# A change to a kernel

A Trainium2 kernel in Tile. Each change is traced through the code before it is run; then its result is given, and at the end why.

## The inputs

From the reference program:

~~~python
D_MODEL = 1024
BATCH = 1
SEQ = 256
DEPTH = 2
N_MIXERS = 2
HEAD_DIM = 128
GDN_HEADS = D_MODEL // HEAD_DIM
GDN_CONV = 4
GDN_CHUNK = 64
NSA_Q_HEADS = D_MODEL // HEAD_DIM
NSA_KV_HEADS = NSA_Q_HEADS // 4
CMP_LEN = 32
CMP_STRIDE = 16
SLC_BLOCK = 64
SLC_TOPK = 16
WINDOW = 512
NSA_Q_BLOCK = 64
MEM_TOKENS = 256
MEM_HEADS = 4
NUM_BUCKETS = 32
MAX_DISTANCE = 128
D_FF = ((8 * D_MODEL // 3 + 255) // 256) * 256
FFN_CONV = 3
MEM_WIDTH = MEM_HEADS * HEAD_DIM
MIX_WIDTH = D_MODEL + MEM_WIDTH
GDN_COLS = 4 * GDN_HEADS * HEAD_DIM + 2 * GDN_HEADS
NSA_KV_WIDTH = NSA_KV_HEADS * HEAD_DIM
NSA_COLS = NSA_Q_HEADS * HEAD_DIM + 6 * NSA_KV_WIDTH + 3 * NSA_Q_HEADS
N_GDN = (DEPTH + 1) // 2
N_NSA = DEPTH // 2
EPS = 1e-6
GRID_W = 64
CTX_LEN = 256
HEAD_DIM_2 = 64
ATTN_WIDTH = D_MODEL // 2
N_Q_HEADS = ATTN_WIDTH // HEAD_DIM_2
N_KV_HEADS = 2
Q_GROUP = N_Q_HEADS // N_KV_HEADS
KV_WIDTH = N_KV_HEADS * HEAD_DIM_2
ATTN_SCALE = HEAD_DIM_2 ** -0.5
Q_BLOCK = 128
N_MOD = 9
def setup_inputs(seed=0):
    out = dict(first_inputs(seed))
    for name, value in second_inputs(seed + 1).items():
        if name != "x":
            out[name + "_2"] = value
    return out
def setup_inputs(seed=0):
    import zlib
    import numpy as np
    out = dict(_drawn_inputs(seed))
    spreads = {}
    factors = {'norm_mix_w': 3.047,
     'norm_ffn_w': 2.767,
     'mem_norm_w': 8.0,
     'gdn_norm_w': 4.857,
     'nsa_cmp_pos_k': 8.0,
     'nsa_cmp_pos_v': 10.825,
     'ffn_conv_b': 4.04,
     'ctx_2': 5.216,
     'b_mod_2': 3.765,
     'qk_norm_g_2': 8.0,
     'pool_scale_2': 5.241,
     'v_norm_g_2': 5.536,
     'b_sp_2': 5.444,
     'rel_bias': 2.908}
    for name, (base, spread) in spreads.items():
        noise = np.random.default_rng([zlib.crc32(name.encode()), seed]).standard_normal(out[name].shape)
        drawn = base * np.exp(spread * noise) if base else spread * noise
        out[name] = __import__('jax').numpy.asarray(drawn.astype(out[name].dtype))
    for name, factor in factors.items():
        out[name] = (out[name] * factor).astype(out[name].dtype)
    return out
~~~

## The kernel

This version passes the check below. Parts that the changes do not touch are left out, as marked.

~~~python
import math
from contextlib import ExitStack
import numpy as np
import concourse.bass as bass
import concourse.tile as tile
from concourse import mybir
from concourse._compat import with_exitstack
F32 = mybir.dt.float32
F32R = mybir.dt.float32r
BF16 = mybir.dt.bfloat16
AF = mybir.ActivationFunctionType
OP = mybir.AluOpType
AX = mybir.AxisListType
P = 128
D = 1024
S = 256
# ... lines 17 to 20 left out
NEG = -1.0e30
C_ID, C_TRIU, C_FLIP, C_MASK, C_ROPE, C_POOL = 0, 128, 256, 384, 1280, 1536
C_END = C_POOL + 2048
def shape_constants():
# ... lines 25 to 38 left out
    cc = np.stack([co, co], 2).reshape(S, 64)
    ss = np.stack([-si, si], 2).reshape(S, 64)
    rope = np.stack([cc, ss], 1).reshape(2, P, 2 * 64)
    c[:, C_ROPE:C_ROPE + 256] = rope.transpose(1, 0, 2).reshape(P, 256)
    pool = np.zeros((S, 4, S), np.float32)
    for g, w in enumerate((2, 4, 8, 16)):
        lo, hi = np.clip(t - w // 2, 0, S), np.clip(t + w // 2, 0, S)
        a = ((t[:, None] >= lo[None, :]) & (t[:, None] < hi[None, :])) / (hi - lo).astype(np.float32)[None, :]
        pool[:, g] = a - np.eye(S)
    c[:, C_POOL:] = pool.reshape(2, P, 4 * S).transpose(1, 0, 2).reshape(P, 2048)
# ... lines 49 to 54 left out
    oh[b, np.arange(512)] = d >= 0
    oh[32] = d < 0
    return c, oh
def bc(ap, dim, n):
    return ap.unsqueeze(dim).to_broadcast([*ap.shape[:dim], n, *ap.shape[dim:]])
# ... lines 60 to 65 stand in the diff
    def k(self, k, sl=slice(None)):
        return self.hi[k // 4][:, k % 4, sl], self.lo[k // 4][:, k % 4, sl]
class Net:
    def __init__(self, ctx, tc, a, out):
        self.ctx, self.tc, self.nc, self.a, self.out = ctx, tc, tc.nc, a, out
        pool = lambda name, **k: ctx.enter_context(tc.tile_pool(name=name, **k))
        self.cst = pool("cst", bufs=1)
        self.wp = pool("wp", bufs=3)
        self.pg = pool("pg", bufs=20)
        self.scp = pool("scp", bufs=8)
        self.sm = pool("sm", bufs=2)
        self.mp = pool("mp", bufs=2)
        self.ps = pool("ps", bufs=8, space=bass.MemoryType.PSUM)
        self.dr = pool("dr", bufs=1, space=bass.MemoryType.DRAM)
        self.n = 0
    def page(self, name, shape=(1024,), dt=F32):
        self.n += 1
        t = self.pg.tile([P, 1024], dt, tag="pg", name=f"{name}{self.n}")
        n = int(np.prod(shape))
        return t[:, :n] if len(shape) == 1 else view(t[:, :n], shape)
    def sc(self, dt=F32):
        self.n += 1
        return self.scp.tile([P, 512], dt, tag="sc", name=f"sc{self.n}")
# ... lines 89 to 97 stand in the diff
    def constants(self):
        nc, a = self.nc, self.a
        dma = nc.sync.dma_start
        c3 = self.cst.tile([P, 384], F32, name="c3")
        dma(c3, a["cst"][:, 0:384])
        self.ident = c3[:, 0:128]
# ... lines 104 to 118 left out
        ps = self.bank()
# ... lines 120 to 138 left out
    def w(self, src, shape):
# ... lines 140 to 142 left out
        raw, hi, lo = mk("raw", F32), mk("whi", F32R), mk("wlo", F32R)
# ... lines 144 to 149 left out
        for i in range(2):
            s = slice(i * n // 2, (i + 1) * n // 2)
            self.nc.vector.tensor_tensor(lo[:, s], raw[:, s], hi[:, s].bitcast(F32), op=OP.subtract)
        return view(hi, shape), view(lo, shape)
    def split(self, hi, lo, src):
        self.nc.scalar.activation(hi, src, AF.Copy)
        self.nc.vector.tensor_tensor(lo, src, hi.bitcast(F32), op=OP.subtract)
    def mm3(self, out, l, r, start, stop):
        mm = self.nc.tensor.matmul
        mm(out, l[0], r[0], start=start, stop=False)
        mm(out, l[0], r[1], start=False, stop=False)
        mm(out, l[1], r[0], start=False, stop=stop)
    def rstd(self, ss, n, scale, tag):
        r = self.small(tag, n)
        self.nc.vector.tensor_scalar(r, ss, scale, EPS, op0=OP.mult, op1=OP.add)
        self.nc.gpsimd.tensor_tensor(r, r, self.mhalf[:, :n], op=OP.pow)
        return r
    def sumsq(self, x):
        ss = self.small("ss", 2)
        for c in range(2):
# ... lines 170 to 175 stand in the diff
        self.nc.gpsimd.tensor_tensor(r, r, self.mhalf[:, :1], op=OP.pow)
        return r
    def norm_t(self, x, t, outs, ss=None):
        nc = self.nc
        r = self.row_rstd(self.sumsq(x) if ss is None else ss)
        tok = slice(t * P, (t + 1) * P)
        xn = [self.sc() for _ in range(2)]
        nc.vector.tensor_scalar(xn[0], x[:, :512], r, None, op0=OP.mult)
        nc.scalar.activation(xn[1], x[:, 512:], AF.Copy, scale=r)
        for b in range(2):
            ps = view(self.transpose4([xn[b][:, k * P:(k + 1) * P] for k in range(4)]), (4, P))
            for gain, shift, o in outs:
                tmp = view(self.sc(), (4, P))
                g = gain[:, 4 * b:4 * b + 4]
                if b == 0:
                    nc.vector.tensor_tensor(tmp, ps, bc(g, 2, P), op=OP.mult)
                    if shift is not None:
                        nc.vector.tensor_tensor(tmp, tmp, bc(shift[:, 4 * b:4 * b + 4], 2, P), op=OP.add)
                else:
                    for k in range(4):
                        if shift is None:
                            nc.scalar.activation(tmp[:, k], ps[:, k], AF.Copy, scale=g[:, k:k + 1])
                        else:
                            nc.scalar.activation(tmp[:, k], ps[:, k], AF.Identity, scale=g[:, k:k + 1],
                                                 bias=shift[:, 4 * b + k:4 * b + k + 1])
                self.split(o.hi[b][:, :, tok], o.lo[b][:, :, tok], tmp)
    def transpose4(self, ins):
        ps = self.bank()
        for i, x in enumerate(ins):
            r, c = x.shape
            self.nc.tensor.transpose(ps[:c, i * P:i * P + r], x, self.ident[:r, :r])
        return ps
    def wcols(self, src, c0, n):
        return self.w(src[:, c0:c0 + n].rearrange("(k p) c -> p k c", p=P), [KD, n])
    def ws(self, w, h, f, out):
        sl = slice(f * P, (f + 1) * P)
        for k in range(KD):
            self.mm3(out, (w[0][:, k, sl], w[1][:, k, sl]), h.k(k), k == 0, k == KD - 1)
    def xs(self, w, h, t, out):
        sl = slice(t * P, (t + 1) * P)
# ... lines 216 to 234 left out
    def tail_rows(self, src, c0, n, h):
        nc = self.nc
        hw = (n + 512) // 2
        banks = [[self.bank() for _ in range(2)] for _ in range(2)]
        for q in range(4):
            w = self.w(src[q * 256:(q + 1) * 256, c0:c0 + 2 * hw].rearrange("(k p) c -> p k c", p=P), [2, 2 * hw])
            for t in range(2):
                for b in range(2):
                    for k in range(2):
                        self.mm3(banks[t][b][:, :hw], h.k(2 * q + k, slice(t * P, (t + 1) * P)),
                                 (w[0][:, k, b * hw:(b + 1) * hw], w[1][:, k, b * hw:(b + 1) * hw]),
                                 q == 0 and k == 0, q == 3 and k == 1)
        small = view(self.small("tail", 48, 1)[:, :2 * n], (2, n))
        qm = self.page("qm", (4, S))
        for t in range(2):
            nc.vector.tensor_copy(small[:, t], banks[t][0][:, :n])
            row = self.sc()
            nc.scalar.activation(row[:, :hw - n], banks[t][0][:, n:hw], AF.Copy, scale=P ** -0.5)
            nc.scalar.activation(row[:, hw - n:], banks[t][1][:, :hw], AF.Copy, scale=P ** -0.5)
            tp = self.transpose4([row[:, i * P:(i + 1) * P] for i in range(4)])
            nc.scalar.activation(qm[:, :, t * P:(t + 1) * P], view(tp, (4, P)), AF.Copy)
        return small, qm
    def down(self, nk, wsrc, lhs, done, streams=1):
        acc = {}
        pend = []
        def run(i, w, hs, t):
            for s in range(streams):
                if i == 0:
                    acc[s, t] = [self.bank() for _ in range(2)]
                h = hs[s][t]
                for c in range(2):
                    for k in range(2):
                        cs = slice(c * 512, (c + 1) * 512)
                        self.mm3(acc[s, t][c], (h[0][:, k], h[1][:, k]), (w[0][:, k, cs], w[1][:, k, cs]),
                                 i == 0 and k == 0, i == nk - 1 and k == 1)
        for i in range(nk):
            w = self.w(wsrc(i), [2, D])
            hs = [lhs(s, i) for s in range(streams)]
            run(i, w, hs, 0)
            if i:
                run(*pend.pop(), 1)
            pend.append((i, w, hs))
        for s in range(streams):
            done(s, 0, acc[s, 0])
        run(*pend.pop(), 1)
        for s in range(streams):
            done(s, 1, acc[s, 1])
    def rows2(self, i, wsrc):
        return wsrc[i * 256:(i + 1) * 256].rearrange("(k p) c -> p k c", p=P)
    def ffn(self, hs, w_up, w_down, done, conv=None):
        nc = self.nc
        n = len(hs)
# ... lines 287 to 302 left out
        for g in range(NFC):
            gates, vals = [None] * n, [None] * n
            for half in range(2):
# ... lines 306 to 309 left out
                for s in reversed(range(n)):
# ... lines 311 to 321 left out
                    for f in range(2):
                        tap = lambda j: self.v(cw, j * 22 + 2 * g + f, 1)
                        p_, y_ = ps[:, f * S:(f + 1) * S], y[:, f * S:(f + 1) * S]
# ... lines 325 to 333 left out
        def lhs(s, i):
            hi, lo = self.sc(F32R), self.sc(F32R)
            self.split(hi, lo, hid[s][i // 2][:, (i % 2) * 512:(i % 2 + 1) * 512])
            hi, lo = view(hi, (2, S)), view(lo, (2, S))
            return [(hi[:, :, t * P:(t + 1) * P], lo[:, :, t * P:(t + 1) * P]) for t in range(2)]
        self.down(NFC, lambda i: self.rows2(i, w_down), lhs, done, n)
    def mem_kv(self, layer):
        nc = self.nc
        h = self.cols("mem")
        for t in range(2):
            m = self.page("m")
            nc.sync.dma_start(m, self.a["mem"][0, t * P:(t + 1) * P])
            self.norm_t(m, t, [(self.v("mem_norm_w", layer * 8, 8), None, h)])
        km, vm = self.page("km", (4, S)), self.page("vm", (2, 512))
        src = self.a["mem_w_kv"][layer]
        self.feature_rows(src, 0, 512, h,
                          lambda f0, ps: nc.scalar.activation(km[:, f0:f0 + 2], view(ps, (2, S)), AF.Copy))
        self.token_rows(src, 512, h, lambda t, ps: nc.scalar.activation(vm[:, t], ps, AF.Copy))
        return km, vm
    def mem_attend(self, qm, kv):
# ... lines 354 to 375 stand in the diff
        _, a, n = s.shape
        mx, sm = self.small("mx", 8), self.small("smx", 8)
        nc.vector.tensor_reduce(mx[:, :a], s, axis=AX.X, op=OP.max, negate=True)
        p = view(self.sc(), (a, n))
        for i in range(a):
            nc.scalar.activation(p[:, i], s[:, i], AF.Exp, bias=mx[:, i:i + 1], accum_out=sm[:, i:i + 1])
        nc.vector.reciprocal(sm[:, :a], sm[:, :a])
        for i in range(a):
            nc.vector.tensor_scalar(p[:, i], p[:, i], sm[:, i:i + 1], None, op0=OP.mult)
        return p
    def gdn(self, h):
        nc, a = self.nc, self.a
        mm = nc.tensor.matmul
        tt, ts, stt = nc.vector.tensor_tensor, nc.vector.tensor_scalar, nc.vector.scalar_tensor_tensor
        src = a["gdn_w_in"][0]
        G = 4
        v2 = lambda x: view(x, (2, 8))
        blk = lambda x: view(x, (G, P))
        four = lambda x: [x[:, i * P:(i + 1) * P] for i in range(G)]
        z = [self.page("z") for _ in range(2)]
# ... lines 396 to 399 left out
        ba, qm = self.tail_rows(src, 4096, 16, h)
# ... lines 401 to 403 left out
        hv, beta, x, e, zz, q2, g, gc, egc, negc, kd, c, nk, aq = (gs[:, i * 16:(i + 1) * 16] for i in range(14))
# ... lines 405 to 408 left out
        ts(beta, beta, 1.0, None, op0=OP.add)
# ... lines 410 to 412 left out
        nc.scalar.activation(e, e, AF.Exp, scale=-1.0)
        ts(zz, e, 2.0, None, op0=OP.add)
        nc.vector.reciprocal(zz, zz)
        tt(zz, zz, e, op=OP.mult)
        tt(q2, zz, zz, op=OP.mult)
# ... lines 418 to 420 left out
        stt(e, e, 1.0, zz, op0=OP.add, op1=OP.mult)
        ts(x, x, 0.0, None, op0=OP.max)
        stt(x, e, 2.0, x, op0=OP.mult, op1=OP.add)
        stt(v2(g), v2(x), -1.0, bc(hv[:, 8:16], 1, 2), op0=OP.mult, op1=OP.mult)
        ps = self.bank()
# ... lines 426 to 428 left out
        tt(kd, ps[:, 16:32], gc, op=OP.subtract)
        nc.scalar.activation(kd, kd, AF.Exp)
        nc.scalar.activation(egc, gc, AF.Exp)
        ts(negc, egc, -1.0, None, op0=OP.mult)
        qkv = {}
        for j, nm in ((1, "k"), (0, "q"), (2, "v")):
            dst = qkv[nm] = [self.page(nm, (8, P)) for _ in range(2)]
            def conv(f0, ps, j=j, dst=dst):
                y = self.sc()
                for f in range(2):
                    tap = lambda i: self.v("gdn_conv_w", i * 24 + j * 8 + f0 + f, 1)
                    p_, y_ = ps[:, f * S:(f + 1) * S], y[:, f * S:(f + 1) * S]
                    nc.scalar.activation(y_, p_, AF.Copy, scale=tap(3))
                    for i in (2, 1, 0):
                        d = 3 - i
                        stt(y_[:, d:], p_[:, :S - d], tap(i), y_[:, d:], op0=OP.mult, op1=OP.add)
                for n in range(2):
                    nc.scalar.activation(dst[n][:, f0:f0 + 2], view(y, (2, S))[:, :, n * P:(n + 1) * P], AF.Silu)
            self.feature_rows(src, j * D, D, h, conv)
# ... lines 448 to 453 stand in the diff
        grp = lambda t, hg: t[:, hg * 512:(hg + 1) * 512]
        for n, hg in units:
            heads = range(hg * G, hg * G + G)
# ... lines 457 to 465 stand in the diff
            nc.scalar.activation(nk[:, us], nk[:, us], AF.Sqrt)
            if n == 0:
                tt(kd[:, us], kd[:, us], c[:, us], op=OP.mult)
                tt(blk(grp(KD_, hg)), blk(tk), bc(kd[:, us], 2, P), op=OP.mult)
            pd = self.transpose4([gc[:, u:u + 1].to_broadcast([P, P]) for u in range(u0, u0 + G)])
            dec = self.sc()
            for i, (d_, p_) in enumerate(zip(four(dec), four(pd))):
                ts(d_, p_, gc[:, u0 + i:u0 + i + 1], 0.0, op0=OP.subtract, op1=OP.min)
            nc.scalar.activation(dec, dec, AF.Exp)
            for i, d_ in enumerate(four(dec)):
                stt(d_, d_, c[:, u0 + i:u0 + i + 1], self.triu, op0=OP.mult, op1=OP.mult)
            for dst, other in ((LT, kT), (AT, qT)):
                ps = self.bank()
                for i, p_ in zip(heads, four(ps)):
# ... lines 480 to 488 stand in the diff
            tv = self.transpose4([vT[n][:, i] for i in heads])
# ... lines 490 to 557 stand in the diff
            tt(f, aqu, rs, op=OP.mult)
            tt(blk(o), blk(o), bc(f, 2, P), op=OP.mult)
            tt(o, o, z[n][:, hg * 512:(hg + 1) * 512], op=OP.mult)
            po = self.transpose4(four(o))
            nw = self.v("gdn_norm_w", 0, 1)
# ... lines 563 to 569 stand in the diff
        nc.vector.memset(tab[0:33, 0:8], NEG)
        nc.sync.dma_start(tab[0:32, 0:8], a["rel_bias"])
        nc.sync.dma_start(hot[:33, :512], a["onehot"])
        ps = self.bank()
        nc.tensor.matmul(ps[:8], tab[:33, 0:8], hot[:33, :512], start=True, stop=True)
        nc.scalar.activation(hot[:8, 512:], ps[:8], AF.Copy)
        scratch = self.dr.tile([8, 512], F32, name="rev")
        nc.sync.dma_start(scratch, hot[:8, 512:])
        outs = []
        for i in range(3):
            r, o = self.page("R"), self.page("bias")
            src = bass.AP(tensor=scratch.tensor, offset=scratch.offset + i * P, ap=[[1, P], [512, 8], [1, P]])
            nc.sync.dma_start(view(r, (8, P)), src)
            for j in range(2):
                sl = slice(j * 512, (j + 1) * 512)
                ps = self.bank()
                nc.tensor.matmul(ps, self.flip, r[:, sl], start=True, stop=True)
                nc.scalar.activation(o[:, sl], ps, AF.Copy)
            outs.append(view(o, (8, P)))
        return outs
# ... lines 590 to 597 left out
        ps = self.bank()
        for hf in range(2):
            self.n += 1
            raw = view(self.wp.tile([P, 2048], F32, tag="raw", name=f"raw{self.n}")[:, :2048], (16, P))
# ... lines 602 to 609 left out
        ps = self.bank()
# ... lines 611 to 618 left out
    def nsa(self, h):
        nc, a = self.nc, self.a
        mm = nc.tensor.matmul
        tt, ts = nc.vector.tensor_tensor, nc.vector.tensor_scalar
        src = a["nsa_w_in"][0]
        two = lambda ps: view(ps, (2, S))
        vt = self.page("v", (2, 2, 256))
        for j, c0 in ((0, 1792), (1, 2304)):
            w = self.wcols(src, c0, 256)
            for t in range(2):
                ps = self.bank()
                self.xs(w, h, t, ps[:, :S])
                nc.scalar.activation(vt[:, j, t], ps[:, :S], AF.Copy)
        kcv = self.page("kcv", (2, 2, S))
        self.feature_rows(src, D, 512, h, lambda f0, ps: nc.scalar.activation(kcv[:, f0 // 2], two(ps), AF.Copy))
        cv = self.page("cv")
        kc = self.compress(kcv[:, 0], self.v("nsa_cmp_pos_k", 0, 32), a["nsa_cmp_w1_k"][0], a["nsa_cmp_w2_k"][0],
                           True, cv[:, 0:256])
        vc = self.compress(kcv[:, 1], self.v("nsa_cmp_pos_v", 0, 32), a["nsa_cmp_w1_v"][0], a["nsa_cmp_w2_v"][0],
                           False, cv[:, 256:512])
        ksw = self.page("ksw", (2, 2, S))
        for c0, j in ((1536, 0), (2048, 1)):
            self.feature_rows(src, c0, 256, h, lambda f0, ps, j=j: nc.scalar.activation(ksw[:, :, j], two(ps), AF.Copy))
        qT = [self.page("q", (4, S)) for _ in range(2)]
        self.feature_rows(src, 0, D, h, lambda f0, ps: nc.scalar.activation(
            qT[f0 // 4][:, f0 % 4:f0 % 4 + 2], two(ps), AF.Copy, scale=P ** -0.5))
        gates, qm = self.tail_rows(src, 2560, 24, h)
        gates = gates.rearrange("p t c -> p (t c)")
        nc.scalar.activation(gates, gates, AF.Exp, scale=-1.0)
        ts(gates, gates, 1.0, None, op0=OP.add)
# ... lines 649 to 718 stand in the diff
            ss = self.small("ss", 2)
            for c in range(2):
                cs = slice(c * 512, (c + 1) * 512)
                x = rows[s][t][:, cs]
                if gates is None:
                    nc.vector.tensor_tensor(x, x, banks[c], op=OP.add)
                else:
                    tmp = self.sc()
                    nc.vector.tensor_tensor(tmp, banks[c], gates[s][:, cs], op=OP.mult)
                    nc.vector.scalar_tensor_tensor(x, tmp, scale, x, op0=OP.mult, op1=OP.add)
                nc.scalar.activation(self.sc(BF16), x, AF.Square, scale=1.0 / 32, accum_out=ss[:, c:c + 1])
            then(s, t, ss)
        return done
    def block1(self):
# ... lines 733 to 737 left out
        self.constants()
        self.mod_init()
        h = self.cols("h")
        for t in range(2):
            self.norm_t(x[t], t, [(self.v("norm_mix_w", 0, 8), None, h)])
# ... lines 743 to 759 stand in the diff
        fin = self.bcast(a["final_norm_w"], self.page("fin"))
        self.h = h2 = self.cols("h")
        def final(s, t, ss):
            r = self.row_rstd(ss)
            nc.vector.scalar_tensor_tensor(x[t], x[t], r, fin, op0=OP.mult, op1=OP.mult)
            self.norm_t(x[t], t, [(*self.mods(0, 0, 0), h2)])
        self.ffn([h], a["ffn_w_up"][1], a["ffn_w_down"][1], self.residual([x], final), ("ffn_conv_w1", "ffn_conv_b1"))
    def mod_init(self):
# ... lines 768 to 770 left out
        for j, n in enumerate(("c_2", "c_ctx_2")):
            nc.scalar.activation(cv[:, :, :, j], bc(self.v(n, 0, 8), 2, 16), AF.Silu)
        self.modd = [self.dr.tile([2, 9 * D], F32, name=f"mod{i}") for i in range(2)]
    def mod_rows(self, layer, pool):
        nc, a = self.nc, self.a
        w, bm = a["w_mod_2"][layer], a["b_mod_2"][layer]
# ... lines 777 to 783 stand in the diff
                nc.sync.dma_start(raw, w[k0 * P:(k0 + kk) * P, g * 2048:g * 2048 + nb * 512].rearrange(
                    "(k p) c -> p k c", p=P))
                for k in range(kk):
                    for j in range(nb):
                        nc.tensor.matmul(ps[32 * j:32 * j + 32], self.cc[:, k0 + k], raw[:, k, j * 512:(j + 1) * 512],
# ... lines 789 to 791 left out
            m = pool.tile([P, 512], F32, tag="mb", bufs=2, name=f"mb{self.n}")
            nc.sync.dma_start(m[:np_], bass.AP(tensor=bm.tensor, offset=bm.offset + g * 2048,
                                               ap=[[512, nb], [0, 32], [1, 512]]))
            nc.vector.tensor_tensor(m[:np_], ps[:np_], m[:np_], op=OP.add)
            for j in range(nb):
                c0 = g * 2048 + j * 512
                nc.sync.dma_start(self.modd[layer][:, c0:c0 + 512], m[32 * j:32 * j + 2])
    def mod_cols(self, pool):
        nc = self.nc
        self.modc = {}
        for layer, c in ((0, 0), (0, 1), (1, 0)):
# ... lines 803 to 813 left out
    def mods(self, layer, j, c=0):
        o = self.modc[layer, c]
        return o[:, (3 * j + 1) * 8:(3 * j + 2) * 8], o[:, 3 * j * 8:(3 * j + 1) * 8]
    def gate(self, layer, j, c=0):
        self.n += 1
        g = self.mp.tile([P, 2 * D], F32, tag="mraw", name=f"gate{self.n}")[:, :D]
        return self.bcast(self.modd[layer][c, j * D:(j + 1) * D], g)
    def gates2(self):
        g = self.mp.tile([P, 2 * D], F32, tag="mraw", name="gates2")
        return [self.bcast(self.modd[0][c, 2 * D:3 * D], g[:, c * D:(c + 1) * D]) for c in range(2)]
    def mixer_a(self, h, hc):
        nc, a = self.nc, self.a
        mm = nc.tensor.matmul
        tt, ts = nc.vector.tensor_tensor, nc.vector.tensor_scalar
        src = a["w_in_a_2"][0]
        mix = [[self.page("mix", (8, P), F32R) for _ in range(2)] for _ in range(2)]
# ... lines 830 to 837 left out
        kv = self.page("kv")
        kT, vt = kv[:, :512], view(kv[:, 512:], (4, P))
        qT = self.page("qT", (4, S))
        pl = self.page("pl", (2, 512))
        def head_norm(x, n, gain):
            sq = view(self.sc()[:, :n * 64], (n, 64))
# ... lines 844 to 861 left out
        def queries(t, ps):
            q = rotate(head_norm(view(ps, (8, 64)), 8, gq[:, 0]), 8, t)
            q2 = self.sc()
            nc.vector.tensor_copy(q2.rearrange("p (i j d) -> p i j d", j=2, d=64),
                                  q.rearrange("p (j i) d -> p i j d", j=2))
            tp = self.transpose4([q2[:, i * P:(i + 1) * P] for i in range(4)])
            nc.scalar.activation(qT[:, :, t * P:(t + 1) * P], view(tp, (4, P)), AF.Copy, scale=0.125)
        self.token_rows(src, 0, h, queries)
        w = self.wcols(src, 512, 256)
        for s, hh in ((1, h), (0, hc)):
            ks = []
            for t in range(2):
                ps = self.bank()
                self.xs(w, hh, t, ps[:, :S])
                nc.scalar.activation(vt[:, 2 * s + t], ps[:, 128:256], AF.Copy)
                k = head_norm(view(ps[:, :P], (2, 64)), 2, gq[:, 1])
                if s:
                    k = rotate(k, 2, t)
                ks.append(k.rearrange("p n d -> p (n d)"))
# ... lines 881 to 901 stand in the diff
        for g in range(4):
            ps = self.bank()
            for k in range(2):
                mm(ps[:, :S], pl[:, k, g * P:(g + 1) * P], avg[k][:, g], start=k == 0, stop=k == 1)
            m = self.sc()
            nc.vector.tensor_copy(m[:, :S], ps[:, :S])
            ps = self.bank()
            mm(ps[:, :S], pw[:, g * P:(g + 1) * P], m[:, :S], start=True, stop=True)
            sc = self.v("pool_scale_2", g, 1)
            for t in range(2):
                hi, lo, p_ = mix[t][0][:, 4 + g], mix[t][1][:, 4 + g], ps[:, t * P:(t + 1) * P]
                nc.scalar.activation(hi, p_, AF.Copy, scale=sc)
                nc.vector.scalar_tensor_tensor(lo, p_, sc, hi.bitcast(F32), op0=OP.mult, op1=OP.subtract)
        return mix
    def mixer_c(self, h):
        nc, a = self.nc, self.a
        mm = nc.tensor.matmul
        src = a["w_in_c_2"][0]
        mix = [[self.page("mix", (8, P), F32R) for _ in range(2)] for _ in range(2)]
        v = [self.page("v") for _ in range(2)]
# ... lines 922 to 928 left out
        def mul(f0, ps):
# ... lines 930 to 937 left out
            for f in range(2):
                pv = lambda x: view(x, (2, 2, P))[:, :, f]
# ... lines 940 to 948 left out
    def mixer_c_consts(self):
# ... lines 950 to 953 left out
        for g in range(2):
            tp = self.transpose4([ws[:, 4 * g + i] for i in range(4)])
            nc.scalar.activation(self.wsT[:, 4 * g:4 * g + 4], view(tp, (4, P)), AF.Copy)
        self.bsp = self.bcast(a["b_sp_2"][0].flatten(), self.page("bsp"))
    def block2(self):
        nc, a = self.nc, self.a
        x = self.x
        ctx = self.mp.tile([P, 2 * D], F32, tag="mraw", name="ctx")
# ... lines 962 to 967 left out
        outs = []
# ... lines 969 to 978 left out
        mix = self.mixer_a(*outs)
        wo = a["w_out_a_2"][0]
        lhs = lambda s, i: [(m[0][:, 2 * i:2 * i + 2], m[1][:, 2 * i:2 * i + 2]) for m in mix]
# ... lines 982 to 986 left out
        h, done = norm_to((0, 5), 1.0, (0, 2))
        self.down(4, wsrc, lhs, done)
        h2, done = norm_to((0, 8), 0.5, (1, 0))
        self.ffn([h], a["ffn_w13_2"][0, 1], a["ffn_w2_2"][0, 1], done)
        h, done = norm_to((1, 2), 0.5, (1, 1))
        self.ffn([h2], a["ffn_w13_2"][1, 0], a["ffn_w2_2"][1, 0], done)
        self.mixer_c_consts()
        mix = self.mixer_c(h)
        h, done = norm_to((1, 5), 1.0, (1, 2))
# ... lines 996 to 1031 left out
~~~

## The check

Each version is built for the chip and then run in the instruction-level simulator with its race detector on. The run must end, and the outputs must be finite and agree with the reference within bounds. A version can fail by a data race, a semaphore race, a deadlock, NaN or inf, wrong values, a read of memory that it has not written, or a refusal by the build. The simulator fills memory that was never written with NaN and refuses most reads of bytes that still belong to an earlier tile. Tile gives a tile its slot at its first write; tiles of one tag take their slots in the order in which the code first writes them, while other ready work may be reordered; a deadlock over slots is found when the kernel is built.

## Change 1, to the kernel above

~~~diff
--- before.py
+++ after.py
@@ -60,6 +60,13 @@
 def view(ap, shape):
     names = "abcd"[:len(shape)]
     return ap.rearrange(f"p ({' '.join(names)}) -> p {' '.join(names)}", **dict(zip(names[1:], shape[1:])))
+def pipeline(items, first, second, ahead):
+    done = []
+    for i in range(len(items) + ahead):
+        if i < len(items):
+            done.append(first(*items[i]))
+        if i >= ahead:
+            second(*items[i - ahead], done[i - ahead])
 class Cols:
     def __init__(self, hi, lo):
         self.hi, self.lo = hi, lo
@@ -89,9 +96,9 @@
     def small(self, tag, n, bufs=None):
         self.n += 1
         return self.sm.tile([P, n], F32, tag=tag, name=f"{tag}{self.n}", bufs=bufs)
-    def bank(self):
+    def bank(self, tag="ps"):
         self.n += 1
-        return self.ps.tile([P, 512], F32, tag="ps", name=f"ps{self.n}")
+        return self.ps.tile([P, 512], F32, tag=tag, bufs=7 if tag == "ps" else 1, name=f"{tag}{self.n}")
     def cols(self, name):
         mk = lambda s: [self.page(name + s, (4, S), F32R) for _ in range(2)]
         return Cols(mk("h"), mk("l"))
@@ -170,6 +177,10 @@
             self.nc.scalar.activation(self.sc(BF16), x[:, c * 512:(c + 1) * 512], AF.Square, scale=1.0 / 32,
                                       accum_out=ss[:, c:c + 1])
         return ss
+    def sumsq4(self, x, out):
+        for i in range(4):
+            self.nc.scalar.activation(self.sc(BF16)[:, :P], x[:, i * P:(i + 1) * P], AF.Square,
+                                      accum_out=out[:, i:i + 1])
     def row_rstd(self, ss):
         r = self.small("rr", 1)
         self.nc.vector.tensor_scalar(r, ss[:, 0:1], ss[:, 1:2], EPS, op0=OP.add, op1=OP.add)
@@ -354,22 +365,23 @@
         nc = self.nc
         km, vm = kv
         out = [self.page("mo", (2, 4, P), F32R) for _ in range(2)]
-        for hp in range(2):
-            for t in range(2):
-                ps = self.bank()
-                for j in range(2):
-                    nc.tensor.matmul(ps[:, j * S:(j + 1) * S], qm[:, 2 * hp + j, t * P:(t + 1) * P],
-                                     km[:, 2 * hp + j], start=True, stop=True)
-                p = self.softmax(view(ps, (2, S)))
-                tp = self.transpose4([p[:, j, k * P:(k + 1) * P] for j in range(2) for k in range(2)])
-                pt = self.sc()
-                nc.scalar.activation(pt, tp, AF.Copy)
-                pv = self.bank()
-                for j in range(2):
-                    for k in range(2):
-                        nc.tensor.matmul(pv[:, j * P:(j + 1) * P], vm[:, k, (2 * hp + j) * P:(2 * hp + j + 1) * P],
-                                         pt[:, (2 * j + k) * P:(2 * j + k + 1) * P], start=k == 0, stop=k == 1)
-                self.split(out[t][:, 0, 2 * hp:2 * hp + 2], out[t][:, 1, 2 * hp:2 * hp + 2], view(pv[:, :256], (2, P)))
+        def scores(hp, t):
+            ps = self.bank()
+            for j in range(2):
+                nc.tensor.matmul(ps[:, j * S:(j + 1) * S], qm[:, 2 * hp + j, t * P:(t + 1) * P],
+                                 km[:, 2 * hp + j], start=True, stop=True)
+            return self.softmax(view(ps, (2, S)))
+        def values(hp, t, p):
+            tp = self.transpose4([p[:, j, k * P:(k + 1) * P] for j in range(2) for k in range(2)])
+            pt = self.sc()
+            nc.scalar.activation(pt, tp, AF.Copy)
+            pv = self.bank()
+            for j in range(2):
+                for k in range(2):
+                    nc.tensor.matmul(pv[:, j * P:(j + 1) * P], vm[:, k, (2 * hp + j) * P:(2 * hp + j + 1) * P],
+                                     pt[:, (2 * j + k) * P:(2 * j + k + 1) * P], start=k == 0, stop=k == 1)
+            self.split(out[t][:, 0, 2 * hp:2 * hp + 2], out[t][:, 1, 2 * hp:2 * hp + 2], view(pv[:, :256], (2, P)))
+        pipeline([(hp, t) for t in range(2) for hp in range(2)], scores, values, 2)
         return out
     def softmax(self, s):
         nc = self.nc
@@ -448,6 +460,7 @@
             if j == 1:
                 zgate(1)
         kT, qT, vT = (qkv[n] for n in "kqv")
+        mo = self.mem_attend(qm, self.mem_kv(0))
         units = [(n, hg) for n in range(2) for hg in range(2)]
         LT, AT, NKV = ([self.page(nm) for _ in range(2)] for nm in ("LT", "AT", "NKV"))
         KD_ = self.page("KD")
@@ -457,9 +470,7 @@
             u0 = n * 8 + hg * G
             us = slice(u0, u0 + G)
             tk = self.transpose4([kT[n][:, i] for i in heads])
-            sq = self.sc()
-            nc.scalar.activation(sq, tk, AF.Square)
-            nc.vector.tensor_reduce(nk[:, us], blk(sq), axis=AX.X, op=OP.add)
+            self.sumsq4(tk, nk[:, us])
             ts(nk[:, us], nk[:, us], EPS, None, op0=OP.add)
             nc.vector.reciprocal(c[:, us], nk[:, us])
             tt(c[:, us], c[:, us], beta[:, us], op=OP.mult)
@@ -480,9 +491,7 @@
                     mm(p_, kT[n][:, i], other[n][:, i], start=True, stop=True)
                 tt(grp(dst[n], hg), ps, dec, op=OP.mult)
             tq = self.transpose4([qT[n][:, i] for i in heads])
-            sq = self.sc()
-            nc.scalar.activation(sq, tq, AF.Square)
-            nc.vector.tensor_reduce(aq[:, us], blk(sq), axis=AX.X, op=OP.add)
+            self.sumsq4(tq, aq[:, us])
             ts(aq[:, us], aq[:, us], EPS, None, op0=OP.add)
             nc.vector.reciprocal(aq[:, us], aq[:, us])
             nc.scalar.activation(aq[:, us], aq[:, us], AF.Sqrt, scale=1.0 / P)
@@ -490,68 +499,80 @@
             tt(blk(grp(NKV[n], hg)), blk(tv), bc(nk[:, us], 2, P), op=OP.mult)
         T, U = ([self.page(nm) for _ in range(2)] for nm in ("T", "U"))
         for lev in range(7):
+            lms, xs, banks = {}, {}, {}
             for n, hg in units:
-                lm = self.sc()
+                lm = lms[n, hg] = self.sc()
                 tt(blk(lm), blk(grp(LT[n], hg)), bc(mask[:, lev * P:(lev + 1) * P], 1, G), op=OP.mult)
+            if lev == 0:
+                for n, hg in units:
+                    tt(blk(grp(U[n], hg)), bc(self.ident, 1, G), blk(lms[n, hg]), op=OP.subtract)
+                for n, hg in units:
+                    nc.scalar.activation(grp(T[n], hg), self.transpose4(four(grp(U[n], hg))), AF.Copy)
+                continue
+            for n, hg in units:
+                px = self.bank()
+                for p_, l_, r_ in zip(four(px), four(lms[n, hg]), four(grp(T[n], hg))):
+                    mm(p_, l_, r_, start=True, stop=True)
+                x_ = xs[n, hg] = self.sc()
+                nc.scalar.activation(x_, px, AF.Copy)
+            for n, hg in units:
+                py = self.bank()
                 t_, u_ = grp(T[n], hg), grp(U[n], hg)
-                if lev == 0:
-                    tt(blk(u_), bc(self.ident, 1, G), blk(lm), op=OP.subtract)
-                    nc.scalar.activation(t_, self.transpose4(four(u_)), AF.Copy)
-                    continue
-                px = self.bank()
-                for p_, l_, r_ in zip(four(px), four(lm), four(t_)):
-                    mm(p_, l_, r_, start=True, stop=True)
-                x_ = self.sc()
-                nc.scalar.activation(x_, px, AF.Copy)
-                py = self.bank()
-                for p_, l_, r_ in zip(four(py), four(u_), four(x_)):
+                for p_, l_, r_ in zip(four(py), four(u_), four(xs[n, hg])):
                     if lev < 6:
                         mm(p_, l_, r_, start=True, stop=True)
                     else:
                         mm(p_, r_, l_, start=True, stop=True)
                 if lev < 6:
                     tt(t_, t_, py, op=OP.subtract)
-                    nc.scalar.activation(u_, self.transpose4(four(t_)), AF.Copy)
                 else:
                     tt(u_, u_, py, op=OP.subtract)
-        state = {}
+            if lev < 6:
+                for n, hg in units:
+                    nc.scalar.activation(grp(U[n], hg), self.transpose4(four(grp(T[n], hg))), AF.Copy)
+        state, os_ = {}, {}
         mix = [[self.page("mix", (8, P), F32R) for _ in range(2)] for _ in range(2)]
+        hgs = [(hg, range(hg * G, hg * G + G)) for hg in range(2)]
+        for n in range(2):
+            ys = {}
+            if n:
+                for hg, heads in hgs:
+                    ps = self.bank()
+                    for i, p_, s_ in zip(heads, four(ps), four(state[hg])):
+                        mm(p_, kT[n][:, i], s_, start=True, stop=True)
+                    for i, p_, r_ in zip(heads, four(ps), four(grp(NKV[n], hg))):
+                        stt(r_, p_, negc[:, n * 8 + i:n * 8 + i + 1], r_, op0=OP.mult, op1=OP.add)
+            for hg, heads in hgs:
+                py = self.bank()
+                for p_, l_, r_ in zip(four(py), four(grp(U[n], hg)), four(grp(NKV[n], hg))):
+                    mm(p_, l_, r_, start=True, stop=True)
+                y = ys[hg] = self.sc()
+                nc.scalar.activation(y, py, AF.Copy)
+            for hg, heads in hgs:
+                o = os_[n, hg] = self.sc()
+                ps = self.bank()
+                if n:
+                    for i, p_, s_ in zip(heads, four(ps), four(state[hg])):
+                        mm(p_, qT[n][:, i], s_, start=True, stop=True)
+                    tt(blk(o), blk(ps), bc(egc[:, n * 8 + hg * G:n * 8 + hg * G + G], 2, P), op=OP.mult)
+                else:
+                    for p_, l_, r_ in zip(four(ps), four(grp(KD_, hg)), four(ys[hg])):
+                        mm(p_, l_, r_, start=True, stop=True)
+                    self.n += 1
+                    state[hg] = self.scp.tile([P, 512], F32, tag="st", name=f"st{hg}", bufs=2)
+                    nc.scalar.activation(state[hg], ps, AF.Copy)
+                po = self.bank()
+                for p_, l_, r_ in zip(four(po), four(grp(AT[n], hg)), four(ys[hg])):
+                    mm(p_, l_, r_, start=True, stop=True)
+                if n:
+                    tt(o, o, po, op=OP.add)
+                else:
+                    nc.vector.tensor_copy(o, po)
         for n, hg in units:
-            heads = range(hg * G, hg * G + G)
-            u0 = n * 8 + hg * G
-            r = grp(NKV[n], hg)
-            if n:
-                ps = self.bank()
-                for i, p_, s_ in zip(heads, four(ps), four(state[hg])):
-                    mm(p_, kT[n][:, i], s_, start=True, stop=True)
-                for i, (p_, r_) in enumerate(zip(four(ps), four(r))):
-                    stt(r_, p_, negc[:, u0 + i:u0 + i + 1], r_, op0=OP.mult, op1=OP.add)
-            py = self.bank()
-            for p_, l_, r_ in zip(four(py), four(grp(U[n], hg)), four(r)):
-                mm(p_, l_, r_, start=True, stop=True)
-            y = self.sc()
-            nc.scalar.activation(y, py, AF.Copy)
-            po = self.bank()
-            for p_, l_, r_ in zip(four(po), four(grp(AT[n], hg)), four(y)):
-                mm(p_, l_, r_, start=True, stop=True)
-            o = self.sc()
-            ps = self.bank()
-            if n:
-                for i, p_, s_ in zip(heads, four(ps), four(state[hg])):
-                    mm(p_, qT[n][:, i], s_, start=True, stop=True)
-                tt(blk(o), blk(ps), bc(egc[:, u0:u0 + G], 2, P), op=OP.mult)
-                tt(o, o, po, op=OP.add)
-            else:
-                nc.scalar.activation(o, po, AF.Copy)
-                for p_, l_, r_ in zip(four(ps), four(grp(KD_, hg)), four(y)):
-                    mm(p_, l_, r_, start=True, stop=True)
-                self.n += 1
-                state[hg] = self.scp.tile([P, 512], F32, tag="st", name=f"st{hg}", bufs=2)
-                nc.scalar.activation(state[hg], ps, AF.Copy)
-            sq, so, f = self.sc(), self.small("cm", G), self.small("cs", G)
-            nc.scalar.activation(sq, o, AF.Square)
-            nc.vector.tensor_reduce(so, blk(sq), axis=AX.X, op=OP.add)
-            aqu = aq[:, u0:u0 + G]
+            o = os_[n, hg]
+            aqu = aq[:, n * 8 + hg * G:n * 8 + hg * G + G]
+            so, f = self.small("cm", G), self.small("cs", G)
+            self.sumsq4(o, so)
             tt(f, aqu, aqu, op=OP.mult)
             tt(f, f, so, op=OP.mult)
             rs = self.rstd(f, G, 1.0 / P, "rso")
@@ -563,7 +584,7 @@
             hi, lo = (m[:, hg * G:(hg + 1) * G] for m in mix[n])
             nc.scalar.activation(hi, blk(po), AF.Copy, scale=nw)
             stt(lo, blk(po), nw, hi.bitcast(F32), op0=OP.mult, op1=OP.subtract)
-        return mix, qm
+        return mix, mo
     def nsa_bias(self):
         nc, a = self.nc, self.a
         tab, hot = self.page("tab"), self.page("hot")
@@ -649,70 +670,76 @@
         nc.vector.reciprocal(gates, gates)
         gates = view(gates, (2, 8, 3))
         bias = self.bias
+        mo = self.mem_attend(qm, self.mem_kv(1))
         mix = [[self.page("mix", (8, P), F32R) for _ in range(2)] for _ in range(2)]
-        for t in range(2):
+        def scores(t, g):
             tok = slice(t * P, (t + 1) * P)
             nk = (t + 1) * P
-            for g in range(2):
-                hs = slice(4 * g, 4 * g + 4)
-                gt = gates[:, t, hs]
-                pr = [self.page("p", (4, nk)) for _ in range(2)]
-                sm, nmx = self.small("smx", 8), self.small("mx", 8)
-                nmv, smv = view(nmx, (4, 2)), view(sm, (4, 2))
+            hs = slice(4 * g, 4 * g + 4)
+            gt = gates[:, t, hs]
+            pr = [self.page("p", (4, nk)) for _ in range(2)]
+            sm, nmx = self.small("smx", 8), self.small("mx", 8)
+            nmv, smv = view(nmx, (4, 2)), view(sm, (4, 2))
+            for i in range(4):
+                ps = view(self.bank()[:, :2 * nk], (2, nk))
+                mm(ps, qT[g][:, i, tok], ksw[:, g, :, :nk], start=True, stop=True)
+                s_ = view(self.sc()[:, :2 * nk], (2, nk))
+                for k in range(t + 1):
+                    sl = slice(k * P, (k + 1) * P)
+                    tt(s_[:, :, sl], ps[:, :, sl], bc(bias[1 - t + k][:, 4 * g + i], 1, 2), op=OP.add)
+                nc.vector.tensor_reduce(nmv[:, i], s_, axis=AX.X, op=OP.max, negate=True)
+                for j in range(2):
+                    nc.scalar.activation(pr[j][:, i], s_[:, j], AF.Exp, bias=nmv[:, i, j:j + 1],
+                                         accum_out=smv[:, i, j:j + 1])
+            ps = self.bank()
+            for i in range(4):
+                mm(ps[:, i * 16:i * 16 + 15], qT[g][:, i, tok], kc[:, g], start=True, stop=True)
+            pc = view(self.sc()[:, :64], (4, 16))[:, :, :15]
+            pcs = view(ps[:, :64], (4, 16))
+            tt(pc[:, :, 0:7], pcs[:, :, 0:7], bias[1 - t][:, hs, 31:P:16], op=OP.add)
+            tt(pc[:, :, 7:15], pcs[:, :, 7:15], bias[2 - t][:, hs, 15:P:16], op=OP.add)
+            cm, csum = self.small("cm", 4), self.small("cs", 4)
+            nc.vector.tensor_reduce(cm, pc, axis=AX.X, op=OP.max)
+            ts(cm, cm, NEG * 0.1, None, op0=OP.max)
+            tt(pc, pc, bc(cm, 2, 15), op=OP.subtract)
+            nc.scalar.activation(pc, pc, AF.Exp)
+            nc.vector.tensor_reduce(csum, pc, axis=AX.X, op=OP.add)
+            ts(csum, csum, 1e-30, None, op0=OP.max)
+            nc.vector.reciprocal(csum, csum)
+            tt(csum, csum, gt[:, :, 0], op=OP.mult)
+            tt(pc, pc, bc(csum, 2, 15), op=OP.mult)
+            nc.vector.reciprocal(sm, sm)
+            tt(smv, smv, gt[:, :, 1:3], op=OP.mult)
+            for j in range(2):
                 for i in range(4):
-                    ps = view(self.bank()[:, :2 * nk], (2, nk))
-                    mm(ps, qT[g][:, i, tok], ksw[:, g, :, :nk], start=True, stop=True)
-                    s_ = view(self.sc()[:, :2 * nk], (2, nk))
-                    for k in range(t + 1):
-                        sl = slice(k * P, (k + 1) * P)
-                        tt(s_[:, :, sl], ps[:, :, sl], bc(bias[1 - t + k][:, 4 * g + i], 1, 2), op=OP.add)
-                    nc.vector.tensor_reduce(nmv[:, i], s_, axis=AX.X, op=OP.max, negate=True)
-                    for j in range(2):
-                        nc.scalar.activation(pr[j][:, i], s_[:, j], AF.Exp, bias=nmv[:, i, j:j + 1],
-                                             accum_out=smv[:, i, j:j + 1])
-                nc.vector.reciprocal(sm, sm)
-                tt(smv, smv, gt[:, :, 1:3], op=OP.mult)
-                for j in range(2):
-                    for i in range(4):
-                        ts(pr[j][:, i], pr[j][:, i], smv[:, i, j:j + 1], None, op0=OP.mult)
-                ps = self.bank()
-                for i in range(4):
-                    mm(ps[:, i * 16:i * 16 + 15], qT[g][:, i, tok], kc[:, g], start=True, stop=True)
-                pc = view(self.sc()[:, :64], (4, 16))[:, :, :15]
-                pcs = view(ps[:, :64], (4, 16))
-                tt(pc[:, :, 0:7], pcs[:, :, 0:7], bias[1 - t][:, hs, 31:P:16], op=OP.add)
-                tt(pc[:, :, 7:15], pcs[:, :, 7:15], bias[2 - t][:, hs, 15:P:16], op=OP.add)
-                cm, csum = self.small("cm", 4), self.small("cs", 4)
-                nc.vector.tensor_reduce(cm, pc, axis=AX.X, op=OP.max)
-                ts(cm, cm, NEG * 0.1, None, op0=OP.max)
-                tt(pc, pc, bc(cm, 2, 15), op=OP.subtract)
-                nc.scalar.activation(pc, pc, AF.Exp)
-                nc.vector.tensor_reduce(csum, pc, axis=AX.X, op=OP.add)
-                ts(csum, csum, 1e-30, None, op0=OP.max)
-                nc.vector.reciprocal(csum, csum)
-                tt(csum, csum, gt[:, :, 0], op=OP.mult)
-                tt(pc, pc, bc(csum, 2, 15), op=OP.mult)
-                po = self.bank()
-                tp = self.transpose4([pc[:, i] for i in range(4)])
-                pt = self.sc()
-                nc.vector.tensor_copy(pt[:15], tp[:15])
-                mm(po, vc[:, g], pt[:15], start=True, stop=False)
-                for j in range(2):
-                    for k in range(t + 1):
-                        tp = self.transpose4([pr[j][:, i, k * P:(k + 1) * P] for i in range(4)])
-                        pt = self.sc()
-                        nc.scalar.activation(pt, tp, AF.Copy)
-                        mm(po, vt[:, j, k, g * P:(g + 1) * P], pt, start=False, stop=j == 1 and k == t)
-                self.split(mix[t][0][:, hs], mix[t][1][:, hs], view(po, (4, P)))
-        return mix, qm
-    def mixed(self, layer, mix, qm, kv, done):
-        mo = self.mem_attend(qm, kv)
+                    ts(pr[j][:, i], pr[j][:, i], smv[:, i, j:j + 1], None, op0=OP.mult)
+            return pc, pr
+        def values(t, g, p):
+            pc, pr = p
+            hs = slice(4 * g, 4 * g + 4)
+            po = self.bank()
+            tp = self.transpose4([pc[:, i] for i in range(4)])
+            pt = self.sc()
+            nc.vector.tensor_copy(pt[:15], tp[:15])
+            mm(po, vc[:, g], pt[:15], start=True, stop=False)
+            for j in range(2):
+                for k in range(t + 1):
+                    tp = self.transpose4([pr[j][:, i, k * P:(k + 1) * P] for i in range(4)])
+                    pt = self.sc()
+                    nc.scalar.activation(pt, tp, AF.Copy)
+                    mm(po, vt[:, j, k, g * P:(g + 1) * P], pt, start=False, stop=j == 1 and k == t)
+            self.split(mix[t][0][:, hs], mix[t][1][:, hs], view(po, (4, P)))
+        pipeline([(t, g) for t in range(2) for g in range(2)], scores, values, 1)
+        return mix, mo
+    def mixed(self, layer, mix, mo, done):
+        order = (4, 5, 0, 1, 2, 3)
         def lhs(s, i):
+            i = order[i]
             if i < 4:
                 return [(m[0][:, 2 * i:2 * i + 2], m[1][:, 2 * i:2 * i + 2]) for m in mix]
             j = 2 * i - 8
             return [(m[:, 0, j:j + 2], m[:, 1, j:j + 2]) for m in mo]
-        self.down(6, lambda i: self.rows2(i, self.a["w_out"][layer]), lhs, done)
+        self.down(6, lambda i: self.rows2(order[i], self.a["w_out"][layer]), lhs, done)
     def residual(self, rows, then, gates=None, scale=1.0):
         nc = self.nc
         def done(s, t, banks):
@@ -743,17 +770,15 @@
         def norm_to(name, o):
             out = self.cols("h")
             return out, self.residual([x], lambda s, t, ss: self.norm_t(x[t], t, [(self.v(name, o, 8), None, out)], ss))
-        mix, qm = self.gdn(h)
-        kv0 = self.mem_kv(0)
+        mix, mo = self.gdn(h)
         h, done = norm_to("norm_ffn_w", 0)
-        self.mixed(0, mix, qm, kv0, done)
+        self.mixed(0, mix, mo, done)
         h2, done = norm_to("norm_mix_w", 8)
         self.ffn([h], a["ffn_w_up"][0], a["ffn_w_down"][0], done, ("ffn_conv_w0", "ffn_conv_b0"))
         self.bias = self.nsa_bias()
-        kv1 = self.mem_kv(1)
-        mix, qm = self.nsa(h2)
+        mix, mo = self.nsa(h2)
         h, done = norm_to("norm_ffn_w", 8)
-        self.mixed(1, mix, qm, kv1, done)
+        self.mixed(1, mix, mo, done)
         for layer in range(2):
             self.mod_rows(layer, self.mp)
         self.mod_cols(self.mp)
@@ -777,7 +802,7 @@
         for g in range(5):
             nb = 4 if g < 4 else 2
             kk = 4 // nb
-            ps = self.bank()
+            ps = self.bank("fill")
             for k0 in range(0, KD, kk):
                 self.n += 1
                 raw = view(pool.tile([P, 2048], F32, tag="mraw", bufs=2, name=f"mraw{self.n}"), (kk, nb * 512))
@@ -881,21 +906,24 @@
             tp = self.transpose4(ks)
             nc.vector.tensor_copy(kT[:, s * S:(s + 1) * S], tp[:, :S])
         self.token_rows(src, 768, h, lambda t, ps: nc.scalar.activation(pl[:, t], ps, AF.Copy))
-        for i in range(4):
-            po = self.bank()
-            for t in range(2):
-                for j in range(2):
-                    ps = self.bank()
-                    mm(ps, qT[64 * j:64 * j + 64, i, t * P:(t + 1) * P], kT[64 * j:64 * j + 64], start=True, stop=True)
-                    p = self.softmax(view(ps, (1, 512)))[:, 0]
-                    tp = self.transpose4([p[:, k * P:(k + 1) * P] for k in range(4)])
-                    pt = self.sc()
-                    nc.scalar.activation(pt, tp, AF.Copy)
-                    for k in range(4):
-                        mm(po[64 * j:64 * j + 64, t * P:(t + 1) * P], vt[:, k, 64 * j:64 * j + 64],
-                           pt[:, k * P:(k + 1) * P], start=k == 0, stop=k == 3)
-            for t in range(2):
-                self.split(mix[t][0][:, i], mix[t][1][:, i], po[:, t * P:(t + 1) * P])
+        outs = {}
+        def scores(i, t, j):
+            ps = self.bank()
+            mm(ps, qT[64 * j:64 * j + 64, i, t * P:(t + 1) * P], kT[64 * j:64 * j + 64], start=True, stop=True)
+            return self.softmax(view(ps, (1, 512)))[:, 0]
+        def values(i, t, j, p):
+            tp = self.transpose4([p[:, k * P:(k + 1) * P] for k in range(4)])
+            pt = self.sc()
+            nc.scalar.activation(pt, tp, AF.Copy)
+            if j == 0:
+                outs[i, t] = self.bank()
+            po = outs[i, t]
+            for k in range(4):
+                mm(po[64 * j:64 * j + 64, :P], vt[:, k, 64 * j:64 * j + 64], pt[:, k * P:(k + 1) * P],
+                   start=k == 0, stop=k == 3)
+            if j:
+                self.split(mix[t][0][:, i], mix[t][1][:, i], po[:, :P])
+        pipeline([(i, t, j) for t in range(2) for i in range(4) for j in range(2)], scores, values, 2)
         avg = [self.page("avg", (4, S)) for _ in range(2)]
         for k in range(2):
             nc.sync.dma_start(avg[k], view(a["cst"][:, C_POOL + k * 1024:C_POOL + (k + 1) * 1024], (4, S)))
~~~

### Trace

1. Hunks in order.
- `pipeline`: issues `first` up to `ahead` items before `second`.
- `bank(tag)`: tag "ps" gets 7 PSUM banks, any other tag 1.
- `sumsq4`: four Square activations with `accum_out`, each into a new bf16 "sc" tile.
- `mem_attend`: split into scores/values, ahead 2; tags "sc", "ps", "mx", "smx".
- `gdn`: `mem_kv(0)` and `mem_attend` move inside; tag "pg" (20 slots).
- `nk`, `aq` sums go through `sumsq4`.
- Level loop staged over the 4 units; "sc", "ps".
- State loop staged by n; `o` tiles kept in `os_`; the norm loop follows.
- `gdn` returns `mo`.
- `nsa`: `mem_kv(1)` moves inside; scores/values, ahead 1; "pg", "sc".
- `mixed`: K chunks in order (4,5,0,1,2,3).
- `block1`: calls adapted.
- `mod_rows`: bank "fill".
- `mixer_a`: ahead 2, one `po` bank per (i,t).

2. Slot rule used below. Tiles of a tag are first written in code order, and a tile takes a slot at its first write. A slot returns after the tile's last access. A cycle needs more tiles held at once than `bufs`, each with a last reader that depends on the waiting write.

3. PSUM. 7 + 1 = 8 banks of 2 KiB. `tail_rows` holds 4 banks plus one transpose. `down` with 2 streams holds `acc[s,0]` and `acc[s,1]`, 8 banks? `acc[s,1]` is opened in `run(*pend.pop(), 1)` at i=1, while `acc[s,0]` is read only in `done` after i = nk-1. With streams=2 that is 2 streams × 2 t × 2 banks = 8 accumulators open together. With streams=1 it is 4, plus transposes in `done`, which fits in 7.

4. Is streams=2 ever used? `ffn` ends in `self.down(NFC, ..., lhs, done, n)` with `n = len(hs)`. Every printed `ffn` call passes one stream. `gates2` broadcasts two gates, for c=0 and c=1. `residual` indexes `gates[s]` and `rows[s]`. `block2` allocates `ctx`, `mod_cols` prepares `(0,0),(0,1),(1,0)`, and `mixer_a(*outs)` takes `h, hc`. The printed `block2` calls cover `[0,1]`, `[1,0]` and later; the call for `ffn_w13_2[0,0]` lies in lines 962 to 978, which are left out. The printed pieces (`gates2`, `modc[0,1]`, `for s in reversed(range(n))`) fit only a two-stream call there, but the call is not printed.

5. That case by hand. i=0, t=0: `acc[0,0]` banks 1,2; `acc[1,0]` banks 3,4. i=1, t=0 accumulates on. Then `run(0,...,1)`: `acc[0,1]` banks 5,6; `acc[1,1][0]` bank 7; `acc[1,1][1]` needs an eighth "ps" slot, and 7 exist. A slot frees only at `done(0,0,...)`, after the t=0 matmuls of the last i. Tile may reorder ready matmuls, so could t=0 run ahead? The waiting matmuls of `acc[1,1][1]` for i=0 read `w` of i=0 ("whi", "wlo", `wp` bufs=3) and `hi`, `lo` of `lhs(1,0)` ("sc"). So `w0` is held. Without reordering help, `w1` and `w2` are held by the same bank's later matmuls. `w3` finds no slot among 3. D_FF = 2816 gives 11 chunks of 256 rows for block 1; block 2's count shares `NFC`. The t=0 group needs `w3` to `w10` to finish, so `done` never runs and no bank frees. The cycle closes. In the passing code 8 slots held exactly these 8 accumulators, and `done(0,0)` frees two banks with `tensor_tensor(tmp, banks[c], ...)` before `norm_t` asks for a transpose bank. The count matches the old constant `bufs=8` exactly.

6. "sc" in `nsa`, ahead 1. `scores(0,0)` leaves `pc` held. `scores(0,1)` takes four `s_`, each freed by its own Exp, and a second `pc`. `values` takes `pt` tiles, each freed by its matmul. At most 2 `pc` plus short-lived tiles, under 8. "smx"/"mx" are last read inside their own `scores`.

7. "sc" in `mem_attend` and `mixer_a`, ahead 2: three `p` and one `pt` held, 4 of 8. Banks: a score bank frees after the Exp, `tp` after its copy, `po` spans j=0,1. Peak is about 3 of 7. In `po`, j=0 writes partitions 0-63 and j=1 writes 64-127; the Trainium skill, "PSUM — Partial Sum Buffer", states that a first matmul clears bits only on the quadrants it writes, so the groups are independent. `split` reads all 128 partitions × 128 columns, all written.

8. "sc" in the level loop: 4 `lm` + 4 `x_` = 8, and each `lm` frees at its `px` matmuls, before its `x_` is written. `py` reads `u_` before the final transposes rewrite it, as in code order. Fits.

9. "sc" in the state loop. n=0: `y0,y1,o00,o01`; the `y` free after `po`. n=1: `y0,y1,o10,o11` plus the two kept `o`: 6. Norm loop: 4 `o` plus `sumsq4` scratch, which has no reader; 8 suffice. At n=0 `o = self.sc()` is first written by `tensor_copy(o, po)`. `state[hg]` is written at n=0 before the n=1 reads. `negc[:, n*8+i]` with i in hg*4..hg*4+3 equals the old `u0+i`.

10. "pg" in `gdn` at `mem_kv(0)`: z 2, qm 1, qkv 6 = 9, with `h` (4) freed after its last projection. `mem_kv` adds 4 cols + m 1, then km, vm: 16 in all. After it: 9 + km, vm + mo 2 = 13, dropping to 10. LT, AT, NKV, KD add 7: 17. By T, U: vT 2 and kT[0], qT[0] are free, 13 + 4 = 17 plus any mask page, which is not printed: 18. LT and T free before mix. Tight but within 20 on printed lines.

11. "pg" in `nsa`: bias 3, vt, cv, ksw 3, qT 2, qm 1 = 9; `mem_kv` peak 9 + 4 + 2 = 15, 16 with `m`. Afterwards 8 + mo 2 = 10, plus two sets of `pr` 4 and mix 4 = 18 at most. It fits.

12. `sumsq4`: ScalarE reads PSUM `tk`, writes bf16 SBUF, accumulates into an fp32 column; legal operands. Tile orders the following `ts(nk...)` after those writes. `mixed`: `order[i]` maps both `lhs` and `rows2`, so rows 1024-1535 meet `mo`; start and stop follow the loop index. `mod_rows`: one "fill" bank, freed by `tensor_tensor(m, ps, m)` before the next g; serial, no cycle.

13. Weighing. The only fault found is the cut of "ps" from 8 to 7 against the 8 accumulators of a two-stream `down`, with `wp` at 3 slots closing the cycle. It holds on every schedule once such a call exists, and the printed helpers point to one. Secondary risks are the page counts at 17 to 18, which would fail the same way. The forecast is a slot deadlock, found when the kernel is built.

Verdict before the run: it deadlocks (chance of passing: 12 in 100).

### Result

The version deadlocked.

~~~text
DeadlockException: Deadlock detected!
Tile gate1512_13123 (needed by I-13124, InstDMACopy from kernel.py::144) is waiting for a slot of tag 'mraw' of pool 'mp' (bufs=2); all of that tag's slots are held by ctx_9024, gates2_9099.
Tile whi1235_11664 (needed by I-11667, InstActivation from kernel.py::156) is waiting for a slot of tag 'whi' of pool 'wp' (bufs=3); all of that tag's slots are held by whi1212_11491, whi1221_11534, whi1230_11601.
Tile raw1250_11852 (needed by I-11855, InstDMACopy from kernel.py::155) is waiting for a slot of tag 'raw' of pool 'wp' (bufs=3); all of that tag's slots are held by raw1235_11663, raw1240_11726, raw1245_11789.
Tile ps1229_11587 (needed by I-11594, InstMatmult from kernel.py::166) is waiting for a slot of tag 'ps' of pool 'ps' (bufs=7); all of that tag's slots are held by ps1217_11505, ps1218_11506, ps1219_11519, ps1220_11520, ps1226_11572, ps1227_11573, ps1228_11586.
Tile sc1238_11674 (needed by I-11676, InstActivation from kernel.py::162) is waiting for a slot of tag 'sc' of pool 'scp' (bufs=8); all of that tag's slots are held by sc1215_11501, sc1216_11502, sc1224_11544, sc1225_11545, sc1233_11611, sc1234_11612, sc1236_11670, sc1237_11671.
If the tiles on a line above must be live at the same time, raise bufs= for their tag or give some of them another tag.
  line 1057, in kernel: nc = build(arrays)
  line 1051, in build: with tile.TileContext(nc) as tc:
~~~

## Trying a fix

Step 5 found this: ps1229 is the eighth accumulator, ps1217 to ps1220 are t=0, ps1226 to ps1228 t=1, and whi1212, whi1221 and whi1230 close the `wp` cycle. Giving `acc[1, 1][1]` the idle "fill" bank supplies the slot and keeps the reservation.

~~~diff
--- before.py
+++ after.py
@@ -272,5 +272,5 @@
             for s in range(streams):
                 if i == 0:
-                    acc[s, t] = [self.bank() for _ in range(2)]
+                    acc[s, t] = [self.bank("fill" if s and t and c else "ps") for c in range(2)]
                 h = hs[s][t]
                 for c in range(2):
~~~

A two-stream `down` now takes seven "ps" banks and the one "fill" bank, eight in all. Every printed "fill" tile of `mod_rows` comes earlier and ends in its bias add, so the new wait can be met. `done(0, 0, ...)` frees two "ps" banks before `norm_t` needs one. The remaining risk is a fault further on in block 2, such as in the staged `mixer_a`, which the deadlock hid; its counts fit. Chance of passing: 86 in 100.

The patched version passed the check.

The run bears out the shortage of one "ps" bank and the forecast that the staged `mixer_a` would hold no second fault; the patched version was not run on a chip. The patch cures the fault. It gives up `mod_rows`' sole use of "fill": in a two-stream `down`, `acc[1, 1][1]` also waits for that tag's last release. No other printed line needs the same change.

## Why change 1 failed

The deciding rule is Tile's slot rule: a tile needs a free slot of its tag at its first write, and a slot returns after the last access of the tile that holds it. In `down`, no accumulator is released before `done(s, 0, acc[s, 0])`, which follows the t=0 matmuls of the last chunk. The same lines passed before because "ps" had 8 slots, exactly enough. With one stream, `s` is 0 and the patch changes nothing.

On a chip. The build stops while the instructions are being ordered, so no program exists and nothing reaches a chip.

The trace in hindsight. The forecast was right. Steps 3 and 5 decided it. Step 4 counts `ffn` calls of block 2 after `[1, 0]` as printed, and none is. It also rested on a two-stream call in left-out lines; the message settles that it exists, since eight accumulator tiles are named while `ctx` and `gates2` are live. Step 5 is right that block 2 shares `NFC`, since `ffn` passes it to `down` in every call; only its value, 11, was inferred from D_FF. Step 10 allowed for an unprinted mask page.

The page risk of step 13 is settled: the patched version keeps those lines and fits in 20.

To carry over. When a change lowers `bufs` of a tag, count the tiles of that tag that each routine holds at once for its largest argument, here streams × halves × banks of accumulators. Then check whether the waiting instruction pins weight or scratch slots that the release depends on.
